# A change to a kernel

A Trainium2 kernel in raw Bass. Each change is traced through the code before it is run; then its result is given, and at the end why.

## The inputs

From the reference program:

~~~python
D_MODEL = 1024
BATCH = 1
SEQ = 512
DEPTH = 1
EPS = 1e-6
N_MOD = 6
CONV_WIDTH = D_MODEL
CONV_KERNEL = 31
MLSTM_HEADS = 4
MLSTM_HEAD_DIM = D_MODEL // MLSTM_HEADS
MLSTM_WIDTH = MLSTM_HEADS * MLSTM_HEAD_DIM
QK_CONV = 4
CHUNK = 64
D_FF = ((8 * D_MODEL + 3 * 256 - 1) // (3 * 256)) * 256
N_GLU = 2 * CONV_WIDTH
N_QK = 2 * MLSTM_WIDTH
N_V = MLSTM_WIDTH
N_O = MLSTM_WIDTH
N_IF = 2 * MLSTM_HEADS
N_MERGE = 2 * D_MODEL
N_IN = N_GLU + N_QK + N_V + N_O + N_IF + N_MERGE
IN_SPLITS = (N_GLU, N_GLU + N_QK, N_GLU + N_QK + N_V, N_GLU + N_QK + N_V + N_O,
             N_GLU + N_QK + N_V + N_O + N_IF)
F_BIAS_OFFSET = N_GLU + N_QK + N_V + N_O + MLSTM_HEADS
DEPTH_2 = 2
N_MEM = 256
HEAD_DIM = 64
MIX_WIDTH = 3 * D_MODEL // 4
MIX_HEADS = MIX_WIDTH // HEAD_DIM
MEM_HEADS = 4
MEM_WIDTH = MEM_HEADS * HEAD_DIM
NSA_KV_GROUPS = 4
NSA_GROUP_SIZE = MIX_HEADS // NSA_KV_GROUPS
KV_WIDTH = NSA_KV_GROUPS * HEAD_DIM
CMP_BLOCK = 32
CMP_STRIDE = 16
SEL_BLOCK = 64
def setup_inputs(seed=0):
    out = dict(first_inputs(seed))
    for name, value in second_inputs(seed + 1).items():
        if name != "x":
            out[name + "_2"] = value
    return out
def setup_inputs(seed=0):
    import zlib
    import numpy as np
    out = dict(_drawn_inputs(seed))
    spreads = {}
    factors = {'conv_dw_b': 8.0,
     'conv_ln_g': 3.247,
     'conv_ln_b': 8.0,
     'b_conv_pw': 8.0,
     'qk_conv_b': 8.0,
     'mlstm_norm_g': 4.103,
     'norm_mem_2': 8.0,
     'rw_w2_2': 25.33,
     'rw_k_k_2': 23.325,
     'rw_lnx_w_2': 11.818,
     'rw_lnx_b_2': 28.792,
     'nsa_gate_b_2': 4.764,
     'nsa_cmp_pos_2': 2.706,
     'rw_k_a_2': 3.319,
     'rw_r_k_2': 2.669}
    for name, (base, spread) in spreads.items():
        noise = np.random.default_rng([zlib.crc32(name.encode()), seed]).standard_normal(out[name].shape)
        drawn = base * np.exp(spread * noise) if base else spread * noise
        out[name] = __import__('jax').numpy.asarray(drawn.astype(out[name].dtype))
    for name, factor in factors.items():
        out[name] = (out[name] * factor).astype(out[name].dtype)
    return out
~~~

## The kernel

This version passes the check below. Parts that the changes do not touch are left out, as marked.

~~~python
from contextlib import ExitStack
import numpy as np
import concourse.bass as bass
from concourse import mybir
P = 128
D = 1024
S = 512
DT = D // P
SLOT_COLS = 256
# ... lines 10 to 16 stand in the diff
MT = 2
HEADS = 12
GROUPS = 4
DH = 64
N_CMP = (S - 32) // 16 + 1
CHUNK = 64
SBUF_END = 224 * 1024
EPS = 1e-6
GN_EPS = 64e-5
BIG = 1.0e30
F32 = mybir.dt.float32
F32R = mybir.dt.float32r
ACT = mybir.ActivationFunctionType
ALU = mybir.AluOpType
AX = mybir.AxisListType
PHASES_LIST = [
    ("ada1", 8, 8),
    ("glu", 8, 8),
    ("qk", 8, 8),
    ("v", 4, 4),
    ("if", 1, 1),
    ("ada2", 16, 16),
    ("pw", 4, 4),
    ("o", 4, 4),
    ("merge", 8, 8),
    ("w_out", 4, 4),
    ("up_a", 22, 22), ("down_a", 12, 4),
    ("memkv0", 2, 2), ("nsa", 11, 11), ("wo0", 4, 4), ("up_b", 22, 22), ("down_b", 12, 4),
    ("memkv1", 2, 2), ("rwkv", 12, 12), ("wo1", 4, 4), ("up_c", 22, 22), ("down_c", 12, 4),
]
def phase_table():
    table, n, u = {}, 0, 0
    for name, slots, units in PHASES_LIST:
        table[name] = (n, u)
        n += slots
        u += units
    return table, n, u
PH, N_SLOTS, N_UNITS = phase_table()
COLS_LIST = [
    ("c", 8), ("b_ada", 48), ("norm_mix_g", 8), ("b_glu", 16), ("b_qk", 16), ("b_o", 8), ("b_merge", 16),
    ("b_i", 1), ("b_f", 1), ("conv_w", 8 * TAPS), ("conv_b", 8), ("ln_g", 8), ("ln_b", 8), ("b_pw", 8),
    ("qk_w", 16 * QK_TAPS), ("qk_b", 16), ("mlstm_g", 8), ("ffn_g", 8), ("final_g", 8),
    ("norm1", 16), ("norm_mem", 16), ("norm2", 16), ("final2", 8),
    ("mu", 21), ("w0", 6), ("a0", 6), ("k_k", 6), ("k_a", 6), ("r_k", 6), ("lnx_w", 6), ("lnx_b", 6),
    ("row_gate_b", 36),
    ("ident", P), ("after", P), ("dist", S), ("dist_c", 4 * N_CMP), ("seen_c", 4 * N_CMP),
]
def cols_table():
    table, at = {}, 0
    for name, n in COLS_LIST:
        table[name] = (at, n)
        at += n
    return table, at
CT, N_COLS = cols_table()
# ... lines 71 to 87 left out
def stream_of_weights(a):
# ... lines 89 to 111 left out
    assert len(slots) == N_SLOTS
    return np.stack(slots)
def parameter_columns(a):
# ... lines 115 to 125 left out
    c["conv_w"] = a["conv_dw_w"][0].reshape(TAPS, 8, P).transpose(2, 1, 0).reshape(P, -1)
# ... lines 127 to 152 left out
    for name, n in COLS_LIST:
        assert c[name].shape == (P, n), (name, c[name].shape)
# ... lines 155 to 208 left out
class Kernel:
# ... lines 210 to 216 left out
    def on(self, name, value):
        return self.sem(name), value + SHARED.get(name, (name, 0))[1]
    def col(self, name, j=0, n=1):
        at, width = CT[name]
        return self.cols[:, at + j:at + j + n]
# ... lines 222 to 264 left out
def pool_convolution(k, pool):
    ch = Chain(pool, k.sem("pool_step"))
    pool.wait_ge(*k.on("psum_free", 4 + PH["qk"][1]))
    acc, tap = k.pool_acc[:], k.pool_tap[:]
    for t in range(CONV_POOL, DT):
        for m in range(TAPS):
            src, w = k.aT[:, t, m:m + S], k.col("conv_w", t * TAPS + m)
            if m == 0:
                if t > CONV_POOL:
                    pool.wait_ge(*k.on("conv_pool", t - CONV_POOL))
                ch.link(pool.tensor_scalar(acc, src, w, k.col("conv_b", t), ALU.mult, ALU.add))
                continue
            ch.link(pool.tensor_scalar(tap, src, w, None, ALU.mult))
            if m < TAPS - 1:
                ch.link(pool.tensor_tensor(acc, acc, tap, ALU.add))
            else:
                pool.tensor_tensor(k.aT[:, t, 0:S], acc, tap, ALU.add).then_inc(k.sem("conv_pool"), 1)
# ... lines 282 to 315 left out
def pe_linear(k, pe, phase, rhs, slots=None, first=0, width=S, natural=False,
# ... lines 317 to 320 left out
    def some(count, n, u):
        def body(i):
            for j in range(count[1]):
                pe.wait_ge(*k.on("psum_free", i * 4 + (u + j + 1)))
                pe_slot(k, pe, n, j, i, 4, rhs, width=width, banks=bank_pair(u + j), natural=natural)
        rounds(pe, count[0], body)
# ... lines 327 to 330 left out
    if slots // 4:
        some((slots // 4, 4), n0, u0)
    if slots % 4:
        some((1, slots % 4), n0 + slots // 4 * 4, u0 + slots // 4 * 4)
# ... lines 335 to 342 left out
def pe_stay_warm(k, pe, bank, count):
    for _ in range(count):
        pe.matmul(k.ps[:, bank], k.one[:], k.cols[:, 0:S], start=True, stop=True)
# ... lines 346 to 393 left out
def pe_mean(k, pe, name, src, tiles, width, bank, inv, ready):
    for t in range(tiles):
        ready(t)
        pe.matmul(k.ps[:, bank, 0:width], inv[:], src(t), start=(t == 0), stop=(t == tiles - 1)) \
            .then_inc(k.sem(name), 1)
def act_squares(k, act, name, src, tiles, width, wbuf=0):
    for t in range(tiles):
        if t >= 2:
            act.wait_ge(*k.on(name + "_sum", t - 1))
        act.activation(k.work[:, wbuf + t % 2, 0:width], src(t), ACT.Square).then_inc(k.sem(name + "_sq"), 1)
def pe_squares(k, pe, name, tiles, width, bank, inv, wbuf=0):
    pe_mean(k, pe, name + "_sum", lambda t: k.work[:, wbuf + t % 2, 0:width], tiles, width, bank, inv,
# ... lines 406 to 414 left out
def dve_scale_split(k, dve, name, src, scale, shift, low, high, tiles, width, func_after=False):
    def one(t):
        if t < tiles:
            if t >= 2:
                dve.wait_ge(*k.on(name + "_lo", t - 1))
            dve.scalar_tensor_tensor(k.work[:, 2 + t % 2, 0:width], src(t), scale(t), k.rstd[:, 0:width],
                                     ALU.mult, ALU.mult).then_inc(k.sem(name + "_t"), 1)
    one(0)
    for t in range(tiles):
        one(t + 1)
        dve.wait_ge(*k.on(name + "_hi", t + 1))
        w = k.work[:, 2 + t % 2, 0:width]
# ... lines 427 to 433 left out
def act_scale_split(k, act, name, shift, high, tiles, width, func=None):
    for t in range(tiles):
        act.wait_ge(*k.on(name + "_t", t + 1))
        w = k.work[:, 2 + t % 2, 0:width]
# ... lines 438 to 451 left out
def pcol(k, name, j):
    at, _ = CT[name]
    if isinstance(j, int):
        return k.cols[:, at + j:at + j + 1]
    return k.cols[:, bass.ds(j + at, 1)]
def ml_scores_range(i):
    return i * P, S - i * P
SC_OFF = [0, 512, 896, 1152]
EARLY_ADA = 6
ADA_AFTER = {"scores": (0, 0, 0, 0), "sums": (2, 2, 2, 2), "var": (1, 1, 0, 0)}
ADA_BANKS = (0, 3)
def pe_mlstm(k, pe):
    pe_all_taken(k, pe, "ada2")
    slots = iter(range(16))
    def modulation(count):
        for _ in range(count):
            j = next(slots)
            if j >= 2:
                pe.wait_ge(*k.on("ada_read", j - 1))
            pe_ada_slot(k, pe, PH["ada2"][0] + j, ADA_BANKS[j % 2])
    modulation(EARLY_ADA)
    pe.wait_ge(*k.on("ml_g", 1))
    for i in range(4):
        mm = pe.transpose(k.ps[:, 4, 4 * i:4 * i + 4], k.rows[0:4, 0, i * P:(i + 1) * P],
                          k.col("ident", 0, 4)[0:4, :])
    mm.then_inc(k.sem("ml_gT"), 1)
    pe.wait_ge(*k.on("ml_rows", 1))
    pe.wait_ge(*k.on("sel_landed", 16))
    pe.wait_ge(*k.on("ml_gcol", 1))
    for h in range(ML_HEADS):
        if h:
            pe.wait_ge(*k.on("ml_std", h))
            pe.wait_ge(*k.on("ml_hc", h))
        pe.wait_ge(*k.on("ada_read", EARLY_ADA + sum(sum(v[:h]) for v in ADA_AFTER.values())))
        sel = k.sel[:, h]
        pe.matmul(k.ps[:, 1], sel, k.rows[0:4, 1], start=True, stop=True)
        pe.matmul(k.ps[:, 2], sel, k.rows[0:4, 2], start=True, stop=True).then_inc(k.sem("ml_bc"), 1)
        for i in range(4):
            t0, n = ml_scores_range(i)
            if 4 * h + i >= 2:
                pe.wait_ge(*k.on("ml_sc", 4 * h + i - 1))
            for c in range(2):
                mm = pe.matmul(k.ps[:, 3 + i % 2, 0:n], k.kT[:, 2 * h + c, t0:t0 + P],
                               k.qT[:, 2 * h + c, t0:S], start=(c == 0), stop=(c == 1))
            mm.then_inc(k.sem("ml_S"), 1)
        modulation(ADA_AFTER["scores"][h])
        for i in range(4):
            t0, n = ml_scores_range(i)
            pe.wait_ge(*k.on("ml_sc", 4 * h + i + 1))
            sc = k.scT[:, SC_OFF[i]:SC_OFF[i] + n]
            for e in range(2):
                pe.matmul(k.ps[:, 5 + e, t0:S], k.v[:, i, h * 256 + e * P:h * 256 + (e + 1) * P], sc,
                          start=(i == 0), stop=(i == 3))
# ... lines 505 to 514 stand in the diff
        mm.then_inc(k.sem("ml_mean"), 1)
        for e in range(2):
            pe.wait_ge(*k.on("ml_sq", 2 * h + e + 1))
# ... lines 518 to 523 stand in the diff
    for j in range(8):
        if j == 7:
            pe.wait_ge(*k.on("ada1_read", 1))
        pe_ada_slot(k, pe, j, 1 + j % 7)
        if j == 1:
            pe.wait_ge(*k.on("consts", 1))
            pe_squares(k, pe, "n1", DT, S, 0, k.inv_d)
    h = (k.h_hi, k.h_lo)
    pe_linear(k, pe, "glu", h, ready="n1_lo")
    pe_linear(k, pe, "qk", h)
    pe_linear(k, pe, "v", h, width=256, natural=True)
    pe_linear(k, pe, "if", h)
    pe_mlstm(k, pe)
    pe_all_taken(k, pe, "pw")
    pe.wait_ge(*k.on("ml_out", 2 * ML_HEADS))
    pe_squares(k, pe, "cln", DT, S, 1, k.inv_d)
    pe_linear(k, pe, "pw", (k.cs_hi, k.cs_lo), ready="cln_lo")
    pe_linear(k, pe, "o", h)
    pe_linear(k, pe, "merge", h)
    pe_linear(k, pe, "w_out", (k.cs_hi, k.cs_lo), ready="y_lo")
    pe_ffn(k, pe, "a")
def pe_ffn(k, pe, name):
    n = "nf" + name
    pe_all_taken(k, pe, "up_" + name)
    pe_squares(k, pe, n, DT, S, 0, k.inv_d)
    pe_linear(k, pe, "up_" + name, (k.h_hi, k.h_lo), ready=n + "_lo")
    pe_down(k, pe, "down_" + name, (k.hid_hi, k.hid_lo), "hid_lo_" + name)
def act_mlstm_gates(k, act):
    act.wait_ge(*k.on("ml_neg", 1))
    act.activation(k.rows[0:4, 3], k.rows[0:4, 3], ACT.Exp).then_inc(k.sem("ml_exp"), 1)
    act.wait_ge(*k.on("ml_exp", 1))
    act.activation(k.rows[0:4, 3], k.rows[0:4, 3], ACT.Ln, bias=1.0).then_inc(k.sem("ml_ln"), 1)
    act.wait_ge(*k.on("ml_fm", 1))
    act.activation(k.rows[0:4, 2], k.rows[0:4, 2], ACT.Exp).then_inc(k.sem("ml_rows"), 1)
def act_mlstm_heads(k, act):
    for h in range(ML_HEADS):
        act.wait_ge(*k.on("ml_nm", h + 1))
        for i in range(4):
            _, n = ml_scores_range(i)
            if i >= 2:
                act.wait_ge(*k.on("ml_sc", 4 * h + i - 1))
            g = k.gcol[:, 4 * i + h:4 * i + h + 1]
            act.activation(k.work[:, 2 + i % 2, 0:P], k.work[:, 1, i * P:(i + 1) * P], ACT.Exp, bias=g) \
                .then_inc(k.sem("ml_D"), 1)
            if i < 3:
                act.activation(k.work[:, 2 + i % 2, P:n], k.work[:, 0, (i + 1) * P:S], ACT.Exp, bias=g) \
                    .then_inc(k.sem("ml_D"), 1)
        for e in range(2):
            act.wait_ge(*k.on("ml_hc", 2 * h + e + 1))
            act.activation(k.work[:, 2 + e], k.qT[:, 2 * h + e], ACT.Square).then_inc(k.sem("ml_sq"), 1)
        act.wait_ge(*k.on("ml_var", h + 1))
        act.activation(k.std[:], k.ps[:, 2], ACT.Sqrt, bias=k.eps[:, 0:1]).then_inc(k.sem("ml_std"), 1)
def scalar_block1(k, act):
# ... lines 577 to 586 left out
    def glu(i, base, j, bank):
        if j % 2:
            act.wait_ge(*k.on("psum_free", i * 4 + (4 + PH["glu"][1] + j - 1)))
            for e in range(2):
                g = i * 4 + (8 + (j // 2) * 2 + e)
                act.activation(k.work[:, e], k.ps[:, bank + e], ACT.Sigmoid, bias=pcol(k, "b_glu", g)) \
                    .then_inc(k.sem("glu_sig"), 1)
    act_linear(k, act, "glu", glu)
    def qk(i, base, j, bank):
# ... lines 596 to 599 left out
        for e in range(2):
            t = slot_tile(i, base, j, e)
            act.wait_ge(*k.on("qk_conv", i * 8 + (2 * j + e + 1)))
            act.activation(pick(k.qkT, t), k.work[:, e], ACT.Silu).then_inc(k.sem("qk_done"), 1)
# ... lines 604 to 611 left out
    for t in range(DT):
# ... lines 613 to 615 left out
        act.activation(k.work[:, t % 2], k.aT[:, t, 0:S], ACT.Square).then_inc(k.sem("cln_sq"), 1)
# ... lines 617 to 619 left out
    def gate(name, phase):
        def evac(i, base, j, bank):
            for e in range(2):
                act.wait_ge(*k.on("psum_free", i * 4 + (4 + PH[phase][1] + base + j)))
                act.activation(k.work[:, e], k.ps[:, bank + e], ACT.Sigmoid,
# ... lines 625 to 638 left out
        dve.tensor_tensor(low(t), src(t), high(t).bitcast(F32), ALU.subtract).then_inc(k.sem(name + "_lo"), 1)
def act_ffn(k, act, name, shift):
    n = "nf" + name
    u0 = PH["up_" + name][1]
    act.wait_ge(*k.on("psum_free", 4 + u0))
    act_squares(k, act, n, lambda t: k.xT[:, t], DT, S)
    act_std(k, act, n, DT, S, 0)
    act_scale_split(k, act, n, shift, lambda t: k.h_hi[:, t], DT, S)
    def evac(i, base, j, bank):
        if j % 2 == 0:
            for e in range(2):
                if e == 0:
                    act.wait_ge(*k.on("psum_free", i * 4 + (4 + u0 + base + j)))
                act.activation(k.work[:, e], k.ps[:, bank + e], ACT.Silu).then_inc(k.sem("silu_" + name), 1)
        else:
            act.wait_ge(*k.on("psum_free", i * 4 + (4 + u0 + base + j + 1)))
            for e in range(2):
                t = i * 4 + (base + j - 1 + e)
                act.activation(pick(k.hid_hi, t), k.work[:, 2 + e], ACT.Copy).then_inc(k.sem("hid_hi_" + name), 1)
    act_linear(k, act, "up_" + name, evac)
    act_down(k, act, "down_" + name)
def dve_linear(k, dve, phase, evac, slots=None, first=0, chain=None, per=0):
    n0, u0 = PH[phase]
    n0, u0 = n0 + first, u0 + first
    slots = slots or dict((p, s) for p, s, _ in PHASES_LIST)[phase]
    def body(i, base, count):
        for j in range(count):
            dve.wait_ge(*k.on("mm_done", i * 8 + 2 * (n0 + base + j + 1)))
            evac(i, base, j, bank_pair(u0 + base + j))
    if slots // 4:
        if chain:
            chained_rounds(chain, slots // 4, per, lambda i: body(i, 0, 4))
        else:
            rounds(dve, slots // 4, lambda i: body(i, 0, 4))
    if slots % 4:
        body(0, slots // 4 * 4, slots % 4)
def dve_ada_slot(k, dve, ch, n, tile, bank, read, before):
    dve.wait_ge(*k.on("w_low", n + 1))
    if before:
        dve.wait_ge(*k.on(read, before))
    for e in range(2):
        c = e * P
        ins = dve.tensor_tensor_reduce(out=k.diag[:], in0=k.ps[:, bank, c:c + P], in1=k.col("ident", 0, P),
                                       scale=1.0, scalar=0.0, op0=ALU.mult, op1=ALU.add,
                                       accum_out=k.mod[:, tile + e:tile + e + 1])
        if e == 0:
# ... lines 685 to 690 stand in the diff
    def some(self, count):
        k, dve = self.k, self.dve
        for _ in range(min(count, TAPS * CONV_POOL - self.at)):
# ... lines 694 to 700 stand in the diff
                self.ch.link(dve.tensor_scalar(acc, src, w, k.col("conv_b", t), ALU.mult, ALU.add))
            elif m < TAPS - 1:
                self.ch.link(dve.scalar_tensor_tensor(acc, src, w, acc, ALU.mult, ALU.add))
            else:
                dve.scalar_tensor_tensor(k.aT[:, t, 0:S], src, w, acc, ALU.mult, ALU.add) \
                    .then_inc(k.sem("conv"), 1)
class Modulation:
    def __init__(self, k, dve, ch):
        self.k, self.dve, self.ch, self.at = k, dve, ch, 0
    def some(self, count):
        for _ in range(count):
            j = self.at
            dve_ada_slot(self.k, self.dve, self.ch, PH["ada2"][0] + j, 16 + 2 * j, ADA_BANKS[j % 2],
                         "ada_read", j)
            self.at += 1
def dve_mlstm_gates(k, dve, ch, mod):
    R = lambda j: k.rows[0:4, j]
    bank = bank_pair(PH["if"][1])
    n = PH["if"][0]
    dve.wait_ge(*k.on("mm_done", 2 * (n + 1)))
    ch.link(dve.tensor_scalar(R(0), k.ps[0:4, bank], k.col("b_i")[0:4, :], None, ALU.add))
    ch.link(dve.tensor_scalar(R(1), k.ps[0:4, bank + 1], k.col("b_f")[0:4, :], None, ALU.add))
    dve.memset(R(4), 0.0).then_inc(k.sem("psum_free"), 1)
    dve.wait_ge(*k.on("psum_free", 4 + PH["if"][1] + 1))
    dve.scalar_tensor_tensor(R(3), R(1), -1.0, R(1), ALU.mult, ALU.min).then_inc(k.sem("ml_neg"), 1)
    mod.some(2)
    dve.wait_ge(*k.on("ml_ln", 1))
    ch.link(dve.scalar_tensor_tensor(R(3), R(1), 0.0, R(3), ALU.min, ALU.subtract))
    ch.link(dve.tensor_tensor_scan(R(1), R(4), R(3), 0.0, ALU.add, ALU.add))
    dve.tensor_tensor(R(0), R(0), R(1), ALU.subtract).then_inc(k.sem("ml_g"), 1)
    dve.wait_ge(*k.on("ml_g", 1))
    ch.link(dve.tensor_tensor_scan(R(3), R(0), R(4), 0.0, ALU.max, ALU.add))
    ch.link(dve.scalar_tensor_tensor(R(2), R(1), -1.0, R(3), ALU.mult, ALU.subtract))
    dve.tensor_scalar(R(1), R(3), -1.0, None, ALU.mult).then_inc(k.sem("ml_fm"), 1)
    dve.wait_ge(*k.on("ml_fm", 1))
    mod.some(EARLY_ADA - 2)
def dve_mlstm_heads(k, dve, ch, conv, mod):
    dve.wait_ge(*k.on("ml_gT", 1))
    dve.tensor_copy(k.gcol[:], k.ps[:, 4, 0:16]).then_inc(k.sem("ml_gcol"), 1)
    for h in range(ML_HEADS):
        dve.wait_ge(*k.on("ml_bc", h + 1))
        ch.link(dve.tensor_copy(k.work[:, 0], k.ps[:, 1]))
        for i in range(4):
            ins = dve.tensor_tensor(k.work[:, 1, i * P:(i + 1) * P], k.work[:, 0, i * P:(i + 1) * P],
                                    k.col("after", 0, P), ALU.add)
            if i < 3:
                ch.link(ins)
        ins.then_inc(k.sem("ml_nm"), 1)
        nd = 0
        for i in range(4):
            t0, n = ml_scores_range(i)
            nd += 2 if i < 3 else 1
            dve.wait_ge(*k.on("ml_S", 4 * h + i + 1))
            dve.wait_ge(*k.on("ml_D", 7 * h + nd))
# ... lines 755 to 761 stand in the diff
        ch.link(dve.reciprocal(k.work[:, 1], k.work[:, 1]))
        for e in range(2):
# ... lines 764 to 774 stand in the diff
            t = 2 * h + e
# ... lines 776 to 782 stand in the diff
    ch.link(dve.memset(k.aT[:, :, 0:TAPS - 1], 0.0))
    dve.memset(k.qpre[:, :, 0:QK_TAPS - 1], 0.0).then_inc(k.sem("consts"), 1)
    dve.memset(k.mod[:], 0.0).then_inc(k.sem("psum_free"), 4)
    dve.wait_ge(*k.on("psum_free", 4))
    dve.wait_ge(*k.on("cols_landed", 16))
    dve_rstd(k, dve, "n1", S)
    for j in range(8):
        dve_ada_slot(k, dve, ch, j, 2 * j, 1 + j % 7, "ada1_read", j)
    dve.wait_ge(*k.on("ada1_read", 8))
    dve.tensor_tensor(k.mod[:, 0:16], k.mod[:, 0:16], k.col("b_ada", 0, 16), ALU.add) \
        .then_inc(k.sem("psum_free"), 8)
    dve.wait_ge(*k.on("psum_free", 4 + PH["glu"][1]))
    ch.link(dve.scalar_tensor_tensor(k.A[:], k.mod[:, 8:16], 1.0, k.col("norm_mix_g", 0, 8), ALU.add, ALU.mult))
    dve_scale_split(k, dve, "n1", lambda t: k.xT[:, t], lambda t: k.A[:, t:t + 1],
                    lambda t: k.mod[:, t:t + 1], lambda t: k.h_lo[:, t], lambda t: k.h_hi[:, t], DT, S)
    def glu(i, base, j, bank):
        if j % 2:
            for e in range(2):
                t = i * 4 + ((j // 2) * 2 + e)
                dve.wait_ge(*k.on("glu_sig", i * 4 + ((j // 2) * 2 + e + 1)))
                u = PH["glu"][1] + j - 1
                if isinstance(t, int):
                    out = k.aT[:, t, TAPS - 1:TAPS - 1 + S]
                else:
                    out = k.aT[:, bass.ds(t, 1), TAPS - 1:TAPS - 1 + S].rearrange("p a n -> p (a n)")
                ins = dve.scalar_tensor_tensor(out, k.ps[:, bank_pair(u) + e], pcol(k, "b_glu", t),
                                               k.work[:, e], ALU.add, ALU.mult)
                if e:
                    ins.then_inc(k.sem("psum_free"), 2)
    dve_linear(k, dve, "glu", glu)
    dve.wait_ge(*k.on("psum_free", 4 + PH["qk"][1]))
    conv = LongConvolution(k, dve, ch)
    def qk(i, base, j, bank):
        for e in range(2):
            t = slot_tile(i, base, j, e)
            dve.wait_ge(*k.on("qk_pre", i * 8 + (2 * j + e + 1)))
            out = k.work[:, e]
            for m in range(QK_TAPS):
                src, w = k.qpre[:, e, m:m + S], pcol(k, "qk_w", t * QK_TAPS + m)
                if m == 0:
                    ins = dve.tensor_scalar(out, src, w, pcol(k, "qk_b", t), ALU.mult, ALU.add)
                else:
                    ins = dve.scalar_tensor_tensor(out, src, w, out, ALU.mult, ALU.add)
                if m < QK_TAPS - 1:
                    ch.link(ins)
            ins.then_inc(k.sem("qk_conv"), 1)
        dve.memset(k.zero[:], 0.0).then_inc(k.sem("psum_free"), 1)
    n0, u0 = PH["qk"]
    for j in range(8):
        dve.wait_ge(*k.on("mm_done", 2 * (n0 + j + 1)))
        qk(0, 0, j, bank_pair(u0 + j))
        conv.some(8)
    dve.wait_ge(*k.on("row_bv_landed", 16))
    def v(i, base, j, bank):
        for e in range(2):
            c = (base + j) * 256
            ins = dve.tensor_tensor(k.v[:, 2 * e:2 * e + 2, c:c + 256],
                                    k.ps[:, bank + e].rearrange("p (t c) -> p t c", t=2),
                                    k.row_bv2[:, :, c:c + 256], ALU.add)
        ins.then_inc(k.sem("psum_free"), 1)
        conv.some(15)
# ... lines 844 to 850 stand in the diff
    dve.wait_ge(*k.on("ada_read", 16))
    dve.tensor_tensor(k.mod[:, 16:48], k.mod[:, 16:48], k.col("b_ada", 16, 32), ALU.add) \
        .then_inc(k.sem("psum_free"), 16)
    dve.wait_ge(*k.on("cln_mean", DT))
    for t in range(DT):
        dve.tensor_tensor(k.aT[:, t, 0:S], k.aT[:, t, 0:S], k.ps[:, 4], ALU.subtract).then_inc(k.sem("cln_c"), 1)
    dve_rstd(k, dve, "cln", S)
    dve_scale_split(k, dve, "cln", lambda t: k.aT[:, t, 0:S], lambda t: pcol(k, "ln_g", t), None,
                    lambda t: k.cs_lo[:, t], lambda t: k.cs_hi[:, t], DT, S)
    def pw(i, base, j, bank):
        for e in range(2):
            t = 2 * (base + j) + e
            ins = dve.tensor_scalar(k.aT[:, t, 0:S], k.ps[:, bank + e], pcol(k, "b_pw", t), None, ALU.add)
            if e == 0:
                ch.link(ins)
        ins.then_inc(k.sem("psum_free"), 1)
    dve_linear(k, dve, "pw", pw)
    dve.wait_ge(*k.on("psum_free", 4 + PH["o"][1]))
    dve.wait_ge(*k.on("ml_out", 2 * ML_HEADS))
    def o(i, base, j, bank):
        for e in range(2):
            t = 2 * (base + j) + e
            dve.wait_ge(*k.on("sig_o", t + 1))
            ins = dve.tensor_tensor(k.qT[:, t], k.qT[:, t], k.work[:, e], ALU.mult)
            if e == 0:
                ch.link(ins)
        ins.then_inc(k.sem("psum_free"), 1)
    dve_linear(k, dve, "o", o)
    dve.wait_ge(*k.on("psum_free", 4 + PH["merge"][1]))
    def merge(i, base, j, bank):
        for e in range(2):
            t = 2 * j + e
            dve.wait_ge(*k.on("sig_merge", 2 * (base + j) + e + 1))
            if base == 0:
                ins = dve.tensor_tensor(k.aT[:, t, 0:S], k.aT[:, t, 0:S], k.work[:, e], ALU.mult)
            else:
                ch.link(dve.tensor_tensor(k.qT[:, t], k.qT[:, t], k.work[:, e], ALU.mult))
                ins = dve.tensor_tensor(k.qT[:, t], k.qT[:, t], k.aT[:, t, 0:S], ALU.add)
            if e == 0:
                ch.link(ins)
        ins.then_inc(k.sem("psum_free"), 1)
        dve.wait_ge(*k.on("psum_free", 4 + PH["merge"][1] + base + j + 1))
    n0, u0 = PH["merge"]
    for s in range(8):
        dve.wait_ge(*k.on("mm_done", 2 * (n0 + s + 1)))
        merge(0, s // 4 * 4, s % 4, bank_pair(u0 + s))
# ... lines 897 to 915 left out
def dve_ffn(k, dve, ch, name, scale, shift, gain):
# ... lines 917 to 921 left out
    def evac(i, base, j, bank):
        if j % 2 == 0:
            return
        for e in range(2):
            dve.wait_ge(*k.on("silu_" + name, i * 4 + (base + j - 1 + e + 1)))
            ins = dve.tensor_tensor(k.work[:, 2 + e], k.work[:, e], k.ps[:, bank + e], ALU.mult)
# ... lines 928 to 931 left out
        for e in range(2):
            t = i * 4 + (base + j - 1 + e)
            dve.wait_ge(*k.on("hid_hi_" + name, i * 4 + (base + j - 1 + e + 1)))
            dve.tensor_tensor(pick(k.hid_lo, t), k.work[:, 2 + e], pick(k.hid_hi, t).bitcast(F32),
# ... lines 936 to 959 left out
def act_memory(k, act, i, before=None):
# ... lines 961 to 970 left out
def pe_memory(k, pe, i):
    s = str(i)
    pe_all_taken(k, pe, "memkv" + s)
    pe_squares(k, pe, "mem" + s, DT, N_MEM, 0, k.inv_d)
    n0, u0 = PH["memkv" + s]
    m = (k.m_hi, k.m_lo)
    pe.wait_ge(*k.on("psum_free", u0 + 1))
    pe_slot(k, pe, n0, 0, 0, 4, m, width=N_MEM, banks=bank_pair(u0), ready="mem" + s + "_lo")
    pe.wait_ge(*k.on("psum_free", u0 + 2))
    par = (n0 + 1) % 2
    pe.wait_ge(*k.on("w_low", n0 + 2))
    for e in range(2):
        for kt in range(DT):
            for a, (x, w) in enumerate(((k.m_hi, k.w_hi[par]), (k.m_hi, k.w_lo[par]), (k.m_lo, k.w_hi[par]))):
                mm = pe.matmul(k.ps[:, bank_pair(u0 + 1) + e, 0:256], x[:, kt, e * P:(e + 1) * P],
                               w[:, kt, :], start=(kt == 0 and a == 0), stop=(kt == DT - 1 and a == 2))
        mm.then_inc(k.sem("mm_done"), 1)
def dve_memory(k, dve, i):
    s = str(i)
    dve_rstd(k, dve, "mem" + s, N_MEM)
    dve_scale_split(k, dve, "mem" + s, lambda t: k.memT[:, t], lambda t: pcol(k, "norm_mem", 8 * i + t), None,
                    lambda t: k.m_lo[:, t], lambda t: k.m_hi[:, t], DT, N_MEM)
    n0, u0 = PH["memkv" + s]
    for j, dst in enumerate((k.mkT, k.mv)):
        dve.wait_ge(*k.on("mm_done", 2 * (n0 + j + 1)))
        b = bank_pair(u0 + j)
        dve.tensor_copy(dst[:], k.ps[:, b:b + 2, 0:N_MEM]).then_inc(k.sem("psum_free"), 1)
def alibi_slopes():
    eight = [2.0 ** -(i + 1) for i in range(8)]
    more = [2.0 ** (-0.5 * (i + 1)) for i in range(16)][0::2][:HEADS - 8]
    return [float(np.float32(v)) for v in eight + more]
TURN_LAG, VALUE_LAG = 2, 4
def attention_tiles(which):
    tiles, groups = [], []
    for i in range(4):
        for kind in which:
            for h0, n in ((0, 4),) if kind == "mem" else ((0, 6), (6, 6)):
                tiles += [(kind, i, h0 + h, len(groups)) for h in range(n)]
                groups.append((kind, i, h0, n, len(tiles)))
    return tiles, groups
def attention_keys(k, kind, i, h):
    half = slice((h % 2) * DH, (h % 2) * DH + DH)
    if kind == "mem":
        q = k.mq[half, h // 2, i * P:(i + 1) * P]
        return q, k.mkT[half, h // 2, :], N_MEM, [(P, k.mv[:, j, h * DH:(h + 1) * DH]) for j in range(2)]
    g = h // 3
    q = k.nq[half, h // 2, i * P:(i + 1) * P]
    if kind == "cmp":
        return q, k.kcb[half, g * N_CMP:(g + 1) * N_CMP], N_CMP, [(N_CMP, k.vcb[:, g, :])]
    keys, values = (k.kds, k.vs) if kind == "sel" else (k.kdw, k.vw)
    return q, keys[half, g, 0:(i + 1) * P], (i + 1) * P, \
        [(P, values[:, j, g * DH:(g + 1) * DH]) for j in range(i + 1)]
# ... lines 1023 to 1028 stand in the diff
            q, keys, width, _ = attention_keys(k, kind, i, h)
            if step >= 3:
                pe.wait_ge(*k.on("at_neg" + s, step - 2))
            pe.matmul(k.ps[:, step % 3, 0:width], q, keys, start=True, stop=True) \
                .then_inc(k.sem("at_scores" + s), 1)
        t = step - TURN_LAG
        if 0 <= t < n:
            kind, i, h, g = tiles[t]
            _, _, width, _ = attention_keys(k, kind, i, h)
            pe.wait_ge(*k.on("at_exp" + s, t + 1))
            if kind == "cmp":
                pe.wait_ge(*k.on("at_seen" + s, sum(x[0] == "cmp" for x in tiles[:t + 1])))
            if t >= 2:
                pe.wait_ge(*k.on("at_pT" + s, t - 1))
            for j in range(-(-width // P)):
                w = min(P, width - j * P)
                mm = pe.transpose(k.ps[0:w, 3 + t % 2, j * P:(j + 1) * P], k.ap[:, t % 4, j * P:j * P + w],
                                  k.col("ident", 0, P))
            mm.then_inc(k.sem("at_turned" + s), 1)
        t = step - VALUE_LAG
        if t >= 0:
            kind, i, h, g = tiles[t]
            _, _, width, values = attention_keys(k, kind, i, h)
            c = (h - groups[g][2]) * DH
            if c == 0 and g >= 3:
                pe.wait_ge(*k.on("at_group" + s, g - 2))
            pe.wait_ge(*k.on("at_pT" + s, t + 1))
            for j, (rows, v) in enumerate(values):
                mm = pe.matmul(k.ps[:, 5 + g % 3, c:c + DH], k.apT[0:rows, t % 3, j * P:(j + 1) * P], v,
                               start=(j == 0), stop=(j == len(values) - 1))
            mm.then_inc(k.sem("at_out" + s), 1)
def act_attention(k, act, which, s):
    tiles, groups = attention_tiles(which)
    for t, (kind, i, h, g) in enumerate(tiles):
        _, _, width, _ = attention_keys(k, kind, i, h)
        c = h - groups[g][2]
        act.wait_ge(*k.on("at_neg" + s, t + 1))
        if c == 0 and g >= 3:
            act.wait_ge(*k.on("at_group" + s, g - 2))
        p = k.ap[:, t % 4, 0:width]
        act.activation(p, p, ACT.Exp, scale=-1.0, bias=k.amax[:, t % 4:t % 4 + 1],
                       accum_out=k.asum[:, g % 3, c:c + 1]).then_inc(k.sem("at_exp" + s), 1)
def dve_attention(k, dve, ch, which, s):
    tiles, groups = attention_tiles(which)
    n = len(tiles)
    for step in range(n + VALUE_LAG + 1):
        t = step - TURN_LAG
# ... lines 1076 to 1109 left out
def dve_combine(k, dve, ch, s, g, group):
# ... lines 1111 to 1120 left out
    at = (768 if kind == "mem" else h0 * DH) - k.cat_from
    dst = k.cat[:, i, at:at + n * DH]
    if kind in ("mem", "cmp"):
        ins = dve.tensor_tensor(dst.rearrange("p (h d) -> p h d", d=DH), src, wb, ALU.mult)
    else:
        tmp = k.work[:, 0, 0:n * DH]
# ... lines 1127 to 1162 left out
def act_norm_stats(k, act, name, after=None):
# ... lines 1164 to 1191 left out
def tensor_layer0(k, pe):
    pe_all_taken(k, pe, "memkv0")
    pe_squares(k, pe, "fin1", DT, S, 0, k.inv_d)
# ... lines 1195 to 1197 left out
    pe_squares(k, pe, "l0", DT, S, 0, k.inv_d)
# ... lines 1199 to 1303 left out
def rw_orders():
# ... lines 1305 to 1310 left out
    for s in range(SETS):
        for p in range(2):
            pe += [(n, s, p) for n in ("U", "A", "TV", "SS", "BON", "TB", "TK", "AA", "AC", "BC")]
            act += [(n, s, p) for n in ("sgw", "a", "kk2", "W", "Wi", "Wp", "std", "natB", "natK")]
            dve += [(n, s, p) for n in ("kk0", "L", "kp", "rk", "at", "hats", "rt", "natV", "bv", "D", "O", "DT",
# ... lines 1316 to 1340 left out
class Steps:
# ... lines 1342 to 1346 left out
    def done(self, ins, name):
        assert self.ORDERS[self.engine][self.n] == name, (self.engine, self.n, name)
        self.n += 1
        ins.then_inc(self.sem, 1)
    def after(self, engine, name):
        self.eng.wait_ge(self.k.sem("rw_" + engine), self.NUMBER[engine][name])
def chunks(ap):
    return ap.rearrange("p (c n) -> p c n", n=CHUNK)
def pe_small(k, pe, bank, lhs, rhs, transpose=False):
    for c in range(CH):
        for half in HALVES:
            cs = slice(c * CHUNK, (c + 1) * CHUNK)
            out = k.ps[half, bank, cs]
            mm = pe.matmul(out, lhs[half, cs], k.i64[half, :] if transpose else rhs[half, cs],
                           start=True, stop=True)
    return mm
def pe_twofold(k, pe, bank, lhs, rhs):
    for c in range(CH):
        for half in HALVES:
            out = k.ps[half, bank + c // 4, c % 4 * 2 * CHUNK:(c % 4 + 1) * 2 * CHUNK]
            mm = pe.matmul(out.rearrange("p (x n) -> p x n", x=2), lhs[half, c * CHUNK:(c + 1) * CHUNK],
                           rhs(half, c), start=True, stop=True)
    return mm
def twofold(k, bank, x):
    return k.ps[:, bank:bank + 2].rearrange("p b (c x n) -> p (b c) x n", x=2, n=CHUNK)[:, :, x]
def apart(tensor, half, first, second):
    d = second - first
    return tensor[half, first:first + 2 * d].rearrange("p (x m) -> p x m", x=2)[:, :, 0:CHUNK]
def tensor_layer1(k, pe):
    st = Steps(k, "pe", pe)
    pe_memory(k, pe, 1)
    pe_all_taken(k, pe, "rwkv")
    pe_squares(k, pe, "l1", DT, S, 0, k.inv_d)
    pe_linear(k, pe, "rwkv", (k.h_hi, k.h_lo), ready="l1_lo")
    pe_all_taken(k, pe, "wo1")
    pe.wait_ge(*k.on("rw_params", 16 * 4))
    st.after("act", "sig_g")
    for s in range(SETS):
        for p in range(2):
            j = 2 * s + p
            js = slice(j * P, (j + 1) * P)
            if s or p:
                st.after("dve", ("CV", s, 0) if p else ("out", s - 1, 1))
                st.after("act", ("natK", s, 0) if p else ("ystd", s - 1, 1))
            st.done(pe.matmul(k.ps[:, 0], k.wa2[HALVES[0], js], k.zwa[HALVES[0]], start=True, stop=True), ("U", s, p))
            st.done(pe.matmul(k.ps[:, 1], k.wa2[HALVES[1], js], k.zwa[HALVES[1]], start=True, stop=True), ("A", s, p))
            st.done(pe_small(k, pe, 6, k.v3[:, j], None, transpose=True), ("TV", s, p))
            st.after("act", ("kk2", s, p))
# ... lines 1395 to 1400 stand in the diff
            st.done(pe_small(k, pe, 7, k.at[:, p], k.t2), ("AA", s, p))
            def at_rt(half, c):
                return apart(k.wide, half, k.at_in_wide + p * S + c * CHUNK, k.r3_in_wide + j * S + c * CHUNK)
            st.after("act", ("std", s, p))
            st.after("dve", ("rt", s, p))
            st.done(pe_twofold(k, pe, 0, k.t2, at_rt), ("AC", s, p))
            st.after("dve", ("bv", s, p))
            st.done(pe_twofold(k, pe, 2, k.t4, at_rt), ("BC", s, p))
        for p in range(2):
            b = 4 * p
            st.after("dve", ("CV", s, 1))
            st.after("act", ("natK", s, 1))
            st.done(pe_small(k, pe, b, k.DT_[p], k.D_[p]), ("D2", s, p))
            st.done(pe_small(k, pe, b + 1, k.D_[p], k.DT_[p]), ("D2T", s, p))
        for p in range(2):
            b = 4 * p
            st.after("dve", ("D2", s, p))
            st.after("act", ("D2T", s, p))
            st.done(pe_small(k, pe, b, k.D2T_[p], k.D2_[p]), ("D4", s, p))
            st.done(pe_twofold(k, pe, b + 1, k.D2_[p], lambda half, c: k.DX[p][half, :, c * CHUNK:(c + 1) * CHUNK]),
                    ("D4T", s, p))
        for p in range(2):
            b = 4 * p
            st.after("dve", ("X1", s, p))
            st.after("act", ("D4T", s, p))
            st.done(pe_small(k, pe, b, k.DT_[p], k.D_[p]), ("D8", s, p))
            st.done(pe_small(k, pe, b + 1, k.D_[p], k.XT_[p]), ("X2", s, p))
        for p in range(2):
            st.after("dve", ("X2", s, p))
            st.done(pe_small(k, pe, 4 * p + 2, k.D2_[p], k.XT_[p]), ("X3", s, p))
        for p in range(2):
            b = 4 * p
            st.after("dve", ("X3", s, p))
            st.done(pe_small(k, pe, b, k.O_[p], k.XT_[p]), ("ZT", s, p))
            st.done(pe_twofold(k, pe, b + 1, k.XT_[p], lambda half, c: apart(
                k.mats, half, k.i64_in_mats, k.O_in_mats[p] + c * CHUNK)), ("X", s, p))
        for p in range(2):
            st.after("dve", ("ZT", s, p))
            st.after("act", ("Z", s, p))
            st.done(pe_small(k, pe, 4 * p + 3, k.DT_[p], k.D_[p]), ("Z2", s, p))
        for p in range(2):
            st.after("act", ("Z2", s, p))
            st.after("dve", ("IZ", s, p))
            st.done(pe_small(k, pe, 4 * p, k.D2T_[p], k.E_[p]), ("U2", s, p))
        for p in range(2):
            st.after("dve", ("U2", s, p))
# ... lines 1447 to 1449 left out
        for c in range(CH):
# ... lines 1451 to 1454 left out
            for p in range(2):
                for half in HALVES:
                    out = k.ps[half, 0, p * DH:(p + 1) * DH]
                    pe.matmul(out, k.at[half, p, cs], k.M[half, m, p], start=True, stop=False)
# ... lines 1459 to 1499 left out
    pe_squares(k, pe, "fin2", DT, S, 0, k.inv_d)
# ... lines 1501 to 1575 left out
def vector_layer1(k, dve, ch):
# ... lines 1577 to 1586 left out
    for t in range(21):
        st.after("act", ("z", t))
        z = k.zbuf[:, t % 2]
        ch.link(dve.tensor_tensor(k.work[:, t % 2], z[:, 0:S], z[:, 1:1 + S], ALU.subtract))
        st.done(dve.scalar_tensor_tensor(dsts[t], k.work[:, t % 2], pcol(k, "mu", t), z[:, 1:1 + S],
# ... lines 1592 to 1647 left out
def vector_pair(k, dve, ch, st, s, p):
# ... lines 1649 to 1669 left out
    st.done(dve.scalar_tensor_tensor(k.at[:, p], k.t2, -1.0, k.t0, ALU.mult, ALU.mult), ("at", s, p))
    st.after("dve", ("at", s, p))
# ... lines 1672 to 1727 left out
def layer1_map(k, region, h_at, rest_at):
    r = region(h_at)
    r.at[0] += 4 * 2 * S
# ... lines 1731 to 1734 left out
    k.at = k.wide[:, 0:2 * S].rearrange("p (a n) -> p a n", a=2)
# ... lines 1736 to 1740 left out
    r.at[0] += 4 * 6 * S
# ... lines 1742 to 1750 left out
    temps_at = r.at[0] + 4 * n_const
# ... lines 1752 to 1764 left out
    k.t0, k.t1, k.t2, k.t3 = (k.work[:, i] for i in range(4))
    k.tb = k.std[:]
    k.D2_ = [t[0], t[1]]
    k.DX = [tmp[:, 2:4], k.work[:, 0:2]]
# ... lines 1769 to 1781 left out
def build(nc, slots, cols, x, row_bv, sel, mem, pos, w1, w2, wa2, g2, rconst, out):
    with ExitStack() as ctx:
# ... lines 1784 to 1797 left out
        k.work = sb("work", [P, 4, S])
        k.std = k.rstd = sb("std", [P, S])
        k.inv_d, k.inv_h, k.one = sb("inv_d", [P, P]), sb("inv_h", [P, P]), sb("one", [P, P])
# ... lines 1801 to 1805 left out
        def region(base):
            at = [base]
            def place(name, shape, dt=F32):
                size = 4 * int(np.prod(shape[1:]))
                t = nc.alloc_sbuf_tensor_at(name, shape, dt, offset=at[0])
                at[0] += -(-size // 32) * 32
                return t
            place.at = at
# ... lines 1814 to 1817 left out
        k.aT = r("aT", [P, DT, TAPS - 1 + S])
        k.qkT = r("qkT", [P, 2 * DT, S])
        k.qT, k.kT = k.qkT[:, 0:DT], k.qkT[:, DT:2 * DT]
        cs_at = r.at[0] - DT * S * 4
# ... lines 1822 to 1824 left out
        k.sel = r("sel", [4, ML_HEADS, P])
        early_at = r.at[0]
# ... lines 1827 to 1831 left out
        assert r.at[0] <= SBUF_END
        r = region(early_at)
        k.scT, k.conv_late = r("scT", [P, 1280]), r("conv_late", [P, S])
# ... lines 1835 to 1847 left out
        stage_at = r.at[0]
# ... lines 1849 to 1866 left out
        assert r.at[0] <= rest_at
# ... lines 1868 to 1926 left out
~~~

## The check

Each version is built for the chip and then run in the instruction-level simulator with its race detector on. The run must end, and the outputs must be finite and agree with the reference within bounds. A version can fail by a data race, a semaphore race, a deadlock, NaN or inf, wrong values, a read of memory that it has not written, or a refusal by the build. The simulator fills memory that was never written with NaN and refuses most reads of bytes that still belong to an earlier tile. The race detector takes semaphore waits and drains, with what follows from them, as order. Queue order serves between TensorE's matmuls and transposes, except in the row-tile case below; on another engine it does not order a compute instruction's write after an earlier compute instruction's read, whatever the distance. It also counts as data races, when nothing orders them, two engines on one PSUM bank and 32-partition quadrant, reads included; two matmuls from different row tiles of one tiling mode into one bank and quadrant; and two Pool instructions in which different Q7 cores both read or both write the same 16 partitions, the cores being counted from each operand's start partition. A wait on an engine's compute instruction covers its earlier compute instructions. Most reads of SBUF or PSUM bytes last written under another tensor's name are refused, padding included.

## Change 1, to the kernel above

~~~diff
--- before.py
+++ after.py
@@ -10,7 +10,7 @@
 FF = 2816
 FT = FF // P
 TAPS = 31
-CONV_POOL = 5
+CONV_POOL = 7
 QK_TAPS = 4
 ML_HEADS = 4
 N_MEM = 256
@@ -505,10 +505,6 @@
             mm = pe.matmul(k.ps[:, 7, t0:S], k.one[:], sc, start=(i == 0), stop=(i == 3))
         mm.then_inc(k.sem("ml_num"), 1)
         modulation(ADA_AFTER["sums"][h])
-        if h == ML_HEADS - 1:
-            pe.wait_ge(*k.on("conv", CONV_POOL))
-            pe.wait_ge(*k.on("conv_pool", DT - CONV_POOL))
-            pe_mean(k, pe, "cln_mean", lambda t: k.aT[:, t, 0:S], DT, S, 4, k.inv_d, lambda t: None)
         pe.wait_ge(*k.on("ml_h", 2 * (h + 1)))
         for e in range(2):
             mm = pe.matmul(k.ps[:, 1], k.inv_h[:], k.qT[:, 2 * h + e], start=(e == 0), stop=(e == 1))
@@ -518,6 +514,9 @@
             mm = pe.matmul(k.ps[:, 2], k.inv_h[:], k.work[:, 2 + e], start=(e == 0), stop=(e == 1))
         mm.then_inc(k.sem("ml_var"), 1)
         modulation(ADA_AFTER["var"][h])
+    pe.wait_ge(*k.on("conv", CONV_POOL))
+    pe.wait_ge(*k.on("conv_pool", DT - CONV_POOL))
+    pe_mean(k, pe, "cln_mean", lambda t: k.aT[:, t, 0:S], DT, S, 4, k.inv_d, lambda t: None)
 def tensor_block1(k, pe):
     pe.wait_ge(*k.on("c_silu", 1))
     pe.wait_ge(*k.on("psum_free", 4))
@@ -685,6 +684,7 @@
             ch.link(ins)
         else:
             ins.then_inc(k.sem(read), 1)
+CONV_EARLY = 4
 class LongConvolution:
     def __init__(self, k, dve, ch):
         self.k, self.dve, self.ch, self.at = k, dve, ch, 0
@@ -694,7 +694,7 @@
             t, m = divmod(self.at, TAPS)
             self.at += 1
             src, w = k.aT[:, t, m:m + S], k.col("conv_w", t * TAPS + m)
-            acc = k.work[:, 2] if t < CONV_POOL - 1 else k.conv_late[:]
+            acc = k.work[:, 2] if t < CONV_EARLY else k.conv_late[:]
             if m == 0:
                 if t:
                     dve.wait_ge(*k.on("conv", t))
@@ -755,7 +755,7 @@
             dve.scalar_tensor_tensor(k.scT[:, SC_OFF[i]:SC_OFF[i] + n], k.ps[:, 3 + i % 2, 0:n], 1.0 / 16,
                                      k.work[:, 2 + i % 2, 0:n], ALU.mult, ALU.mult).then_inc(k.sem("ml_sc"), 1)
         ch.link(dve.tensor_copy(k.work[:, 0], k.ps[:, 2]))
-        conv.some(6)
+        conv.some(9)
         dve.wait_ge(*k.on("ml_num", h + 1))
         ch.link(dve.tensor_tensor(k.work[:, 0], k.ps[:, 7], k.work[:, 0], ALU.max))
         ch.link(dve.scalar_tensor_tensor(k.work[:, 1], k.ps[:, 7], -1.0, k.work[:, 0], ALU.mult, ALU.max))
@@ -764,11 +764,13 @@
             dve.tensor_tensor(k.qT[:, 2 * h + e], k.ps[:, 5 + e], k.work[:, 1], ALU.mult) \
                 .then_inc(k.sem("ml_h"), 1)
         mod.some(ADA_AFTER["sums"][h])
+        conv.some(3)
         dve.wait_ge(*k.on("ml_mean", h + 1))
         for e in range(2):
             dve.wait_ge(*k.on("ml_h", 2 * h + e + 1))
             dve.tensor_tensor(k.qT[:, 2 * h + e], k.qT[:, 2 * h + e], k.ps[:, 1], ALU.subtract) \
                 .then_inc(k.sem("ml_hc"), 1)
+        conv.some(6)
         dve.wait_ge(*k.on("ml_std", h + 1))
         ch.link(dve.reciprocal(k.rstd[:], k.std[:]))
         for e in range(2):
@@ -776,7 +778,7 @@
             dve.scalar_tensor_tensor(k.qT[:, t], k.qT[:, t], pcol(k, "mlstm_g", t), k.rstd[:],
                                      ALU.mult, ALU.mult).then_inc(k.sem("ml_out"), 1)
         mod.some(ADA_AFTER["var"][h])
-        conv.some(5)
+        conv.some(6)
 def vector_block1(k, dve, ch):
     for ap, value in ((k.inv_d, 1.0 / D), (k.inv_h, 1.0 / 256), (k.one, 1.0), (k.eps, EPS)):
         ch.link(dve.memset(ap[:], value))
@@ -844,7 +846,7 @@
     dve_linear(k, dve, "v", v)
     mod = Modulation(k, dve, ch)
     dve_mlstm_gates(k, dve, ch, mod)
-    assert conv.at == TAPS * (CONV_POOL - 1)
+    assert conv.at == TAPS * CONV_EARLY
     dve_mlstm_heads(k, dve, ch, conv, mod)
     assert conv.at == TAPS * CONV_POOL
     assert mod.at == 16
@@ -1023,6 +1025,7 @@
 def pe_attention(k, pe, which, s):
     tiles, groups = attention_tiles(which)
     n = len(tiles)
+    pe_stay_warm(k, pe, 7, 8)
     for step in range(n + VALUE_LAG):
         if step < n:
             kind, i, h, g = tiles[step]
@@ -1395,6 +1398,7 @@
             st.done(pe.matmul(k.ps[:, 2], k.blk1[:], k.t3, start=True, stop=True), ("SS", s, p))
             st.after("dve", ("rk", s, p))
             st.done(pe.matmul(k.ps[:, 3], k.blk1[:], k.tb, start=True, stop=True), ("BON", s, p))
+            pe_stay_warm(k, pe, 7, 7)
             st.after("dve", ("hats", s, p))
             st.done(pe_small(k, pe, 4, k.t2, None, transpose=True), ("TB", s, p))
             st.done(pe_small(k, pe, 5, k.t4, None, transpose=True), ("TK", s, p))
~~~

### Trace

1. The diff, hunk by hunk.
 - `CONV_POOL = 7`: DVE convolves tiles 0 to 6 and Pool only tile 7.
 - The `cln_mean` block (bank 4, `aT`, waits on `conv` and `conv_pool`) moves from inside head 3 to after the head loop.
 - `CONV_EARLY = 4` replaces `CONV_POOL - 1` in choosing `acc` (`work[:, 2]` or `conv_late`).
 - The per-head DVE calls become `conv.some(9)`, `(3)`, `(6)`, `(6)`; they were 6 and 5.
 - The assert uses `CONV_EARLY`.
 - `pe_attention` begins with 8 warm matmuls into bank 7.
 - `tensor_layer1` gets 7 warm matmuls into bank 7 between BON and TB.

2. Do the tap counts meet both asserts? Early taps are 8 × `conv.some(8)` = 64 in qk, and 4 × `conv.some(15)` = 60 in v. The sum is 124 = 31 × 4, which meets the first assert. Each head asks for 9+3+6+6 = 24, so four heads ask for 96 and 93 remain. `min(count, TAPS * CONV_POOL - self.at)` caps the total at 217. At head 3 the counter starts at 196 and goes 205, 208, 214, 217. Both asserts hold.

3. Accumulator choice. Old `t < CONV_POOL - 1` was `t < 4`, and new `t < CONV_EARLY` is also `t < 4`. Tiles 4, 5 and 6 share `conv_late`. Could tile 5's first tap overwrite `conv_late` while tile 4's last tap still reads it? At m == 0 the code has `dve.wait_ge(*k.on("conv", t))`. For t = 5 that asks for 5 increments, the fifth being tile 4's final instruction, which is the reader. Closed. ACT's writes to `work[:, 2 + i % 2]` do not meet the taps, since no tile below 4 remains when the heads begin.

4. Sources of tiles 5 and 6. DVE now reads `aT[:, 5]` and `aT[:, 6]`, which its own `glu` wrote. The glu loop ends in `psum_free` increments, and `dve.wait_ge(*k.on("psum_free", 4 + PH["qk"][1]))` stands before the convolution object is made. The leading pad was memset in `vector_block1`, before that wait. The last tap's write to `aT[:, t, 0:S]` follows taps that are linked. No missing order appears.

5. Pool. `range(7, 8)` has one trip. At m = 0, `t > CONV_POOL` is false, so there is no wait. At m = 30 `conv_pool` goes to 1. PE asks for `DT - CONV_POOL` = 1, and `conv` for 7, which tiles 0 to 6 supply. The values agree, and each tile has exactly one writer.

6. Can the moved block deadlock? The last three DVE taps come after `dve.wait_ge(*k.on("ml_std", h + 1))` at h = 3. ACT gives `ml_std` after `ml_var` 4, which PE now issues before it waits on `conv` 7. Left inside head 3, the old wait would have blocked `ml_mean` and closed a cycle. In its new place PE has issued all it owes: modulation slots 6 + 8 + 2 = 16 are out, so DVE's `ada_read` 16 can be met too. DVE then waits on `cln_mean` 8, which needs only `conv` and `conv_pool`. No cycle.

7. Waits that leave head 3 with the removed block are `conv` and `conv_pool`. Did the `ml_mean` and `ml_var` matmuls into banks 1 and 2 rest on them? PE still has `pe.wait_ge(*k.on("ml_h", 2 * (h + 1)))`, and DVE's copies out of banks 1 and 2 precede `ml_h`. The `ml_sq` waits remain.

8. Bank 4 at the new place: its last use is score i = 3 of head 3, read by DVE under `ml_sc` 16, and PE waited for 16 before its value product. ADA_BANKS are 0 and 3. DVE reads bank 4 after all eight `cln_mean` increments, and only then overwrites `aT`. The next bank 1 writes, `pe_squares(... "cln" ...)`, come after `ml_out` 8.

9. Neighbours of the new DVE calls. After the `ml_h` products, `conv.some(3)` touches `aT`, `cols` and `conv_late`, none of which those products use. After `ml_hc`, `conv.some(6)` is equally disjoint. The `ml_h` and `ml_hc` waits remain. The `DRAIN` that follows every DVE op does not make a read-after-write safe, by the Trainium skill's page "VectorE: DVE Perf Modes"; here the taps go through `ch.link` or a `conv` wait. The body of `Chain` is left out; its use elsewhere implies a wait.

10. `conv_late` now lives to the end of head 3, where formerly it ended in head 2 (22 + 9 taps). Could another tensor take its bytes? The neighbour `scT` is placed beside it, not over it. Whatever `cs_hi` and `cs_lo` cover is written after `cln_c`, hence after `cln_mean` and so after `conv` 7. Closed by that wait.

11. Warm matmuls in `tensor_layer1`. Operands are `k.one` [128, 128] and `k.cols[:, 0:S]`; the output is 512 fp32, one bank, `start=True`. Both are written and still in use. The bank's previous data is `AA`. At p = 1, does anyone still read it? The top of the trip has `st.after("dve", ("CV", s, 0))`, and the printed DVE order lists D, O and DT with no CV before them, so the mask readers come earlier. At p = 0 with s > 0 the waits are `out` and `ystd` of the previous set. At the first trip `pe_all_taken(k, pe, "wo1")` stands in front.

12. Is `AA` behind the warm matmuls ordered? Both are TensorE; the Trainium skill's page "TensorE: Matmul & The Clock Gate" says matmuls start and end in program order. The exception in the check is for different row tiles of one tiling mode. The warm matmul uses the full 128 rows, while `pe_small` uses 64-row halves whose outputs lie on different quadrants. Modes differ, so queue order serves. `AA` writes all 8 chunks × 64 = 512 columns on both halves with `start=True`, so no warm value survives.

13. Warm matmuls in `pe_attention`. Bank 7 belongs to groups with g % 3 == 2. In this call the first such group starts after `at_pT`, which follows scores issued after the warm matmuls, so that pair is ordered, and the first value matmul of each slice overwrites. Could an earlier reader of bank 7 be alive at entry? Scores go to banks 0 to 2 at entry without waits, so the callers must already free those banks. Whether the same wait covers bank 7 depends on left-out lines around the call sites. If two attention calls followed each other directly, the last bank 7 group would need a wait. This cannot be decided from the printed lines.

14. Weighing. The convolution split adds up exactly, and the block was moved to the place that removes the cycle. The riskiest new access is the warm write to bank 7 at the entry of `pe_attention`: a PSUM race there is possible, but no printed line shows a live reader. In layer 1 the same kind of write is closed by `st.after("dve", ("CV", s, 0) if p else ("out", s - 1, 1))`. The forecast is a pass, with a data race as the main alternative.

Verdict before the run: it passes the check (chance of passing: 76 in 100).

### Result

The version passed the check.

## Why change 1 passed

A near version deadlocked:

~~~text
DeadlockException: Deadlock detected!
simulate(): machine quiescent with 14 timeline(s) still parked — deadlock:
  Core 0: PE waits for DVE, DVE waits for PE.
  The program has branches, so an instruction said to be still to come may never run.
  Core 0: PE is stuck at I-8317 (EventSemaphore, just before kernel.py:397): conv (Sem170) is 6 and must be >= 7. DVE I-3484 (TensorScalarPtr, kernel.py:706) would add 1, but comes 15 instructions after I-3459, where DVE is stuck.
  Core 0: DVE is stuck at I-3459 (EventSemaphore
~~~

From that version to this one:

~~~diff
--- before.py
+++ after.py
@@ -506,8 +506,4 @@
         mm.then_inc(k.sem("ml_num"), 1)
         modulation(ADA_AFTER["sums"][h])
-        if h == ML_HEADS - 1:
-            pe.wait_ge(*k.on("conv", CONV_POOL))
-            pe.wait_ge(*k.on("conv_pool", DT - CONV_POOL))
-            pe_mean(k, pe, "cln_mean", lambda t: k.aT[:, t, 0:S], DT, S, 4, k.inv_d, lambda t: None)
         pe.wait_ge(*k.on("ml_h", 2 * (h + 1)))
         for e in range(2):
@@ -519,4 +515,7 @@
         mm.then_inc(k.sem("ml_var"), 1)
         modulation(ADA_AFTER["var"][h])
+    pe.wait_ge(*k.on("conv", CONV_POOL))
+    pe.wait_ge(*k.on("conv_pool", DT - CONV_POOL))
+    pe_mean(k, pe, "cln_mean", lambda t: k.aT[:, t, 0:S], DT, S, 4, k.inv_d, lambda t: None)
 def tensor_block1(k, pe):
     pe.wait_ge(*k.on("c_silu", 1))
~~~

The move could most easily have broken at `pe.wait_ge(*k.on("conv", CONV_POOL))`. With `CONV_POOL = 7`, DVE owes 217 taps. At head 3 its counter goes 196, 205, 208 before `dve.wait_ge(*k.on("ml_mean", h + 1))`, 214 before the `ml_std` wait, and 217 only at the last `conv.some(6)`. The seventh `conv` increment therefore follows both waits, which PE feeds with `ml_mean` and `ml_var`.

The near version kept the wait inside `if h == ML_HEADS - 1:`, ahead of `ml_mean`. Its message shows the cycle: PE stuck with `conv` at 6, needing 7, while I-3484, which would add 1, comes 15 instructions after I-3459, where DVE is stuck. The message is cut before naming that wait; it is likely `ml_mean`. After the head loop, PE has already issued `ml_mean`, `ml_var` and all 16 modulation slots, so DVE can finish.

The old kernel was safe with the wait in head 3. Its 31 late taps, at 6 + 5 per head, ended in head 2, so `conv` reached 5 earlier.

The deciding rule comes from the code, and the message confirms it: a wait must not precede work that its own signal needs.

The trace in hindsight. The forecast was right. Step 6 decided it and described the cycle of the near version; the recount of step 2 (124, 196, 205, 208, 214, 217) holds.

Step 11 is false in "The bank's previous data is `AA`": at p = 0 with s > 0, the printed `Z2` of p = 1 wrote bank `4 * p + 3` = 7 after `AA`. Its cover by the `out` and `ystd` waits rests on left-out lines, and so does the place of `AA`'s reader before `CV`, since the DVE order is printed only in part.

Step 9 guesses at `Chain`, and step 13 leaves the callers of `pe_attention` open. The pass shows that the detector found no race on bank 7 at either place; it settles nothing about the chip.

To carry over. When work is spread later into an engine's loop, count at which trip its last signal falls, and check that the engine waiting for that signal has already issued everything that the signalling engine waits for before it.
